# A change to a kernel

A Trainium2 kernel in raw Bass. Each change is traced through the code before it is run; then its result is given, and at the end why.

## The inputs

From the reference program:

~~~python
D_MODEL = 1024
BATCH = 1
SEQ = 256
DEPTH = 2
N_MIXERS = 4
N_HEADS = 8
HEAD_DIM = D_MODEL // N_HEADS
ROPE_THETA = 10000.0
Q_BLOCK = 128
HG_CHUNK = 64
DA_HALF = HEAD_DIM // 2
NSA_GROUPS = 2
NSA_HPG = N_HEADS // NSA_GROUPS
CMP_BLOCK = 32
CMP_STRIDE = 16
SLC_BLOCK = 64
SLC_TOPK = 16
WINDOW = 512
NSA_Q_BLOCK = 64
D_FF = 2816
N_EXPERTS = 8
TOP_K = 2
D_FF_EXPERT = 3584
MOE_BLOCK = 128
LN_EPS = 1e-5
NEG = -1e30
FORCE = 1e9
DEEPNORM_ALPHA = (2 * DEPTH) ** 0.25
DEEPNORM_BETA = (8 * DEPTH) ** -0.25
N_A_LAYERS = DEPTH // 2
N_B_LAYERS = DEPTH - N_A_LAYERS
CONV_WIDTH = 31
N_HEADS_2 = 16
HEAD_DIM_2 = D_MODEL // N_HEADS_2
D_FF_2 = 4 * D_MODEL
D_PLE = 256
EPS = 1e-6
NEG_BIG = -1e30
_drawn_inputs = setup_inputs
def setup_inputs(seed=0):
    out = dict(first_inputs(seed))
    for name, value in second_inputs(seed + 1).items():
        if name != "x":
            out[name + "_2"] = value
    return out
def setup_inputs(seed=0):
    import zlib
    import numpy as np
    out = dict(_drawn_inputs(seed))
    spreads = {}
    factors = {'hg_lb': 8.0,
     'hg_norm_g': 8.0,
     'da_norm_g': 8.0,
     'mix_norm_2': 3.388,
     'conv_b_pw1_2': 8.0,
     'conv_b_dw_2': 4.07,
     'conv_ln_g_2': 3.149,
     'conv_ln_b_2': 8.0,
     'conv_b_pw2_2': 2.697,
     'kv_norm_2': 6.17,
     'ple_norm_2': 8.0}
    for name, (base, spread) in spreads.items():
        noise = np.random.default_rng([zlib.crc32(name.encode()), seed]).standard_normal(out[name].shape)
        drawn = base * np.exp(spread * noise) if base else spread * noise
        out[name] = __import__('jax').numpy.asarray(drawn.astype(out[name].dtype))
    for name, factor in factors.items():
        out[name] = (out[name] * factor).astype(out[name].dtype)
    return out
~~~

## The kernel

This version passes the check below. Parts that the changes do not touch are left out, as marked.

~~~python
import math
from contextlib import ExitStack
import numpy as np
import concourse.bass as bass
from concourse import mybir
P = 128
D = 1024
SEQ = 256
NB = SEQ // P
KT = D // P
NH = 8
DEPTH = 2
W = 512
HALF = W // 2
D_FF, D_FFE = 2816, 3584
# ... lines 16 to 48 left out
BLOCKS = [(b, q) for b in range(NB) for q in range(2)]
# ... lines 50 to 90 left out
        self.halves = []
# ... lines 92 to 102 left out
    def use(self, chunk, part, told=None):
# ... lines 104 to 142 left out
def _program(nc, t, ctx):
# ... lines 144 to 147 left out
    acc = ctx.enter_context(nc.psum_tensor("acc", [P, 4, W], F32))
    up = ctx.enter_context(nc.psum_tensor("up", [P, 2, W], F32))
# ... lines 150 to 155 left out
    xTh, xTl = xT[:, 0], xT[:, 1]
# ... lines 157 to 163 left out
    hTh = sb("hTh", [P, 2, W], F32R)
    hTl = sb("hTl", [P, 2, W], F32R)
# ... lines 166 to 191 left out
    gs = lam[:, 260:261]
# ... lines 193 to 232 left out
    give_banks = [acc[:, 2, :], acc[:, 3, :], up[:, 0, :], up[:, 1, :]]
# ... lines 234 to 246 left out
    yeh, yel = xTh[:, :, P:2 * P], xTl[:, :, P:2 * P]
    pick = arena[:, 2, 0:2 * P].rearrange("p (b n) -> p b n", b=NB)
    give = arena[:, 2, 2 * P:4 * P].rearrange("p (b n) -> p b n", b=NB)
    pickT = hTl[:, 1, 0:2 * P]
# ... lines 251 to 307 left out
    EU = D_FFE // W
# ... lines 309 to 312 left out
    LAST = NE - 1
# ... lines 314 to 319 left out
    def late(at):
        return lambda per, plus: at(per, plus - STORED * per)
# ... lines 322 to 333 left out
    after = []
# ... lines 335 to 361 left out
        for t0 in OWN_BANKS:
# ... lines 363 to 368 left out
    s_lo = sem("s_lo")
    s_used = sem("s_used")
    s_Th = sem("s_Th")
# ... lines 372 to 392 left out
    s_Te = sem("s_Te")
# ... lines 394 to 410 left out
    moe = {n: sem(f"moe_{n}") for n in ("picked", "given", "gath", "xgh", "xg", "turned", "pickT", "gate", "up", "act", "st", "T", "Th", "Te",
                                      "hi", "lo", "used", "down", "yeh", "yel", "give", "added", "row", "row_f", "row_no", "fetched",
# ... lines 413 to 436 left out
    def hidden(u, tile, tokens=slice(0, SEQ)):
        if u == 7:
            return [a[:, tile, tokens] for a in (xTh, xTl)]
        at = tile % 2 * SEQ
        return [a[:, tile // 2, at + tokens.start:at + tokens.stop] for a in (hTh, hTl)]
    def hidden_pair(u, x):
        if u == 7:
            return [flat(a[:, 2 * x:2 * x + 2, :]) for a in (xTh, xTl)]
        return [a[:, x, :] for a in (hTh, hTl)]
    def hidden_banks(x):
        return (up, tp)[x]
    hidden_no = lambda i, u, x: 14 * i + 2 * (u - 1) + x + 1
# ... lines 449 to 454 stand in the diff
    H_CV, H_F, H_G, H_Q, H_FIN = 0, (1, 4), (2, 5), 3, 6
    A_HG, A_FF, A_DA = 0, NB, 2 * NB
    A_PW2 = 3 * NB
    A_F0, A_O1, A_F1 = 4 * NB, 5 * NB, 6 * NB
    @block.sync
    def _(sp):
        ld = lambda out, in_, s: sp.dma_start(out, in_).then_inc(s, 16)
        kp = lambda w: w.rearrange("(k p) n -> p k n", p=P)
        def wait_part(c, part):
            if RING <= c < c_after or c >= c_after + RING:
                before = (c - RING, part)
                sp.wait_ge(s_lo, (pl.halves.index(before) if before in pl.halves else pl.last_half[c - RING]) + 1)
        PART = [slice(0, 4), slice(4, 8)]
        PART_ROWS = [slice(0, D // 2), slice(D // 2, D)]
# ... lines 469 to 472 left out
        def pair_chunk(c, wa, wb, col):
            for part in range(2):
                wait_part(c, part)
                for m, w in enumerate((wa, wb)):
# ... lines 477 to 483 left out
        for i, c in enumerate(HG_CHUNKS):
            if i == 0:
                for k, n, ready in ((0, 2, s_first), (2, 2, s_second), (4, 4, w_ready[0][1])):
                    ld(ring_k(c_hg)[:, k:k + n, :], kp(t["hg_w_in"][k * P:(k + n) * P, c * W:(c + 1) * W]), ready)
# ... lines 488 to 516 left out
        def load_half(at, t_, p, w, k, cols_, n, waits=True):
# ... lines 518 to 525 left out
        def load_down(at, t_, p, w, u):
            for part in (1, 0) if u == 0 else (0, 1):
                load_half(at, t_, p + part, w, u * W + part * HALF, slice(0, D), 2, waits=u > 0 or part == 1)
# ... lines 529 to 538 left out
        sp.wait_ge(s_lo, before_moe)
# ... lines 540 to 577 left out
        for b in range(NB):
            for q, ready in enumerate((s_finA, s_finD)):
                sp.wait_ge(ready, b + 1)
# ... lines 581 to 584 left out
    def _(pool):
# ... lines 586 to 596 left out
        with nc.allow_non_contiguous_dma(reason="small parameters"):
# ... lines 598 to 613 left out
            for i, s in enumerate(((t["ln_g"][0, 1], t["ln_b"][0, 1]), (t["ln_g"][1, 0], t["ln_b"][1, 0]),
# ... lines 615 to 619 left out
                if i == 1:
                    pool.wait_ge(at_og, NH * NB)
                    for x, a in enumerate((t["mix_norm_2"][0], t["mix_norm_2"][1], t["kv_norm_2"], t["ffn_norm_2"][0],
                                           t["ffn_norm_2"][1], t["ple_norm_2"][0], t["ple_norm_2"][1], t["conv_b_dw_2"][0],
                                           t["conv_ln_g_2"][0], t["conv_ln_b_2"][0])):
                        pool.dma_start(vec_rows[x * KT:(x + 1) * KT, :], a.rearrange("(k p) -> k p", p=P)).then_inc(s_rowform, 16)
# ... lines 626 to 712 left out
    def _(act):
# ... lines 714 to 720 left out
        def copy_turn(t_, out, in_):
            act.wait_ge(s_T, t_ + 1)
            f(out, in_, ACT.Copy).then_inc(s_Te, 1)
# ... lines 724 to 729 left out
        def split(n=1):
            nonlocal nsplit
            for _ in range(n):
# ... lines 733 to 735 left out
                c, part = pl.halves[q]
                if q == 0:
                    act.wait_ge(s_first, 16)
                    f(wh[:, 0, 0:D], raw_half(0)[:, 0:D], ACT.Copy).then_inc(s_qh, 1)
                    act.wait_ge(s_second, 16)
                    f(wh[:, 0, D:2 * D], raw_half(0)[:, D:2 * D], ACT.Copy).then_inc(s_hi, 1)
                    nsplit += 1
                    continue
                else:
                    act.wait_ge(w_ready[c % RING][part], pl.part_ready[c, part])
                if q >= SPLITS and not before_moe <= q < before_moe + SPLITS:
                    told, count = pl.told[q - SPLITS]
                    act.wait_ge(told_by[told], count)
                f(wh[:, q % SPLITS, :], raw_half(q), ACT.Copy).then_inc(s_hi, 1)
                nsplit += 1
# ... lines 751 to 756 stand in the diff
                tt = t0 + x
                dst = hi[:, 4 * q:4 * q + 4, b * P:(b + 1) * P]
                src = bank_of(tt).rearrange("p (k n) -> p k n", k=4)
                if gain is None:
                    turn_hi(tt, dst, src)
                else:
                    act.wait_ge(s_T, tt + 1)
# ... lines 764 to 769 stand in the diff
        def step_copy_halves(tt, chunk, b, scale=1.0):
            act.wait_ge(s_T, tt + 1)
            src = tp[:, tt % 2, :].rearrange("p (k n) -> p k n", k=4)
            for c, r in enumerate(HALF_ROWS):
                ins = f(qz[c][r, 4 * chunk:4 * chunk + 4, b * P:(b + 1) * P], src[r], ACT.Copy, scale=scale)
            ins.then_inc(s_Te, 1)
        acts = [0]
        def step_act(g, out, in_, func, **kw):
# ... lines 778 to 801 left out
        def ple_out(n):
            act.wait_ge(s_pp, n + 1)
            f(p_out[:, n % 4 * W:(n % 4 + 1) * W], (acc[:, 0, :], acc[:, 1, :], up[:, 1, :], acc[:, 0, :])[n] if n < 4 else acc[:, n - 4, :],
              ACT.Copy).then_inc(s_ppe, 1)
# ... lines 806 to 810 left out
        def row_roots(stage):
            for b in range(NB):
                act.wait_ge(s_sq, NB * stage + b + 1)
                f(sc[:, b, 1:2], sc[:, b, 2:3], ACT.Sqrt, scale=1.0 / D, bias=RMS_BIAS).then_inc(s_rt, 1)
# ... lines 815 to 823 left out
        for i, c in enumerate(HG_CHUNKS):
# ... lines 825 to 842 left out
            if i == 6:
                act.wait_ge(s_lbA, 1 + NB)
                f(lf_first[0], lf[:, :, 0:HALF], ACT.Copy).then_inc(hg_fh, 1)
# ... lines 846 to 855 left out
            if i == 3:
                act.wait_ge(s_big, 16)
                for b in range(NB):
                    f(lev[b][:, :, :], big[:, H_LEV + (1 - b) * P:H_LEV + (1 - b) * P + 2 * W].rearrange("p (a n) -> p a n", a=2),
                      ACT.Copy).then_inc(hg_lev, 1)
        act.wait_ge(s_lbA, 1 + 2 * NB)
        act.wait_ge(s_up, g_hg + 8 * NB)
        for n in range(NH * NB + 3):
            if n == 1:
                f(lfh[:, :, HALF:W], lf[:, :, HALF:W], ACT.Copy).then_inc(hg_fh, 1)
            elif 2 <= n < 2 + NB:
                f(lfh[:, n - 2, W:D], lf[:, n - 2, W:D], ACT.Copy).then_inc(hg_fh, 1)
# ... lines 868 to 871 left out
            if 3 <= n < NH * NB + 3:
# ... lines 873 to 875 left out
                if b == 0:
                    f(hgX, hg_cross, ACT.Copy).then_inc(hg_x, 1)
# ... lines 878 to 880 left out
        f(rs[:, :, :], ss[:, :, :], ACT.Sqrt, scale=1.0 / P, bias=LN_BIAS).then_inc(s_hn, 1)
# ... lines 882 to 884 left out
        def mlp(g0, ts, gate, width, down_halves, scale=None, after_turns=None, by_block=False):
            for u in range(len(ts) // NB):
# ... lines 887 to 897 left out
                for b in range(NB):
                    tt = ts[NB * u + b]
# ... lines 900 to 906 left out
        for w, w_hi in ((wr, wrh), (wf, wfh)):
            f(w_hi[:, :, :], w[:, :, :], ACT.Copy).then_inc(s_wh, 1)
# ... lines 909 to 913 left out
        for c in range(6):
# ... lines 915 to 921 left out
            if c == 1:
                act.wait_ge(s_cst, 16)
                for part, src in ((ident_r, ident), (mask_r, causal[:, P:2 * P])):
                    f(part, src, ACT.Copy).then_inc(at_mask, 1)
# ... lines 926 to 935 left out
        for n in range(NA + 3):
            if n < NA:
                exps(n, n % NB, 0, pair_bank(n), 4)
            if 1 <= n <= NA:
# ... lines 940 to 942 left out
                f(half[:, m % 2, 0:w], tp[:, m % 2, 0:w], ACT.Copy).then_inc(at_Te, 1)
# ... lines 944 to 950 left out
        f(rs[:, :, :], ss[:, :, :], ACT.Sqrt, scale=1.0 / P, bias=LN_BIAS).then_inc(s_hn, 1)
        act.wait_ge(s_pT, 1)
        for i in range(DEPTH):
            f(half[:, i, :], up[:, i, :], ACT.Copy).then_inc(s_pTe, 1)
# ... lines 955 to 965 left out
        def split_half(at, t_, p):
            x = half_no(t_, p)
            act.wait_ge(m_ready[x % RAW], at(PASS // RAW * 16, 16 * (x // RAW + 1)))
            if x >= SPLITS:
# ... lines 970 to 973 left out
                act.wait_ge(moe[freed_by], at({"used": 3 * EU}.get(freed_by, EU), n) if x >= FIRST else n)
            f(wh[:, x % SPLITS, :], raw[:, x % RAW, :], ACT.Copy).then_inc(moe["hi"], 1)
        def gathered(at, q):
            act.wait_ge(moe["gath"], at(2, q + 1))
            f(xgh[:, 4 * q:4 * q + 4, :], acc[:, 2 + q, :].rearrange("p (k n) -> p k n", k=4), ACT.Copy).then_inc(moe["xgh"], 1)
        def turned_hidden(at, t_):
            act.wait_ge(moe["T"], at(EU, t_))
            f(hTh[:, 0, :], tp[:, 0, :], ACT.Copy).then_inc(moe["Th"], 1)
        def gate_act(at, t_):
            act.wait_ge(moe["gate"], at(EU, t_ + 1))
            wait_count(act, moe["st"], at(EU, t_))
            f(half[:, 0, :], up[:, 0, :], ACT.Silu).then_inc(moe["act"], 1)
        def store_out(at):
            act.wait_ge(moe["down"], at(EU, EU))
            f(out_rows, flat(acc[:, 0:2, :]), ACT.Copy).then_inc(moe["out"], 1)
        def expert_out(at):
            act.wait_ge(moe["down"], at(EU, EU))
            f(yeh, acc[:, 0:2, :].rearrange("p a (k n) -> p (a k) n", n=P), ACT.Copy, scale=gs[:, 0:1]).then_inc(moe["yeh"], 1)
        def expert(at, before, following, stores=False, gives=True):
            for t_ in range(1, EU + 1):
                if t_ < EU or following is not None:
                    split_half(at, t_, 2)
                    if t_ == 1 and before is not None:
                        (store_out if stores else expert_out)(before)
                    split_half(at, t_, 3)
                down = 4 if t_ < EU or following is not None else 0
                if not down:
# ... lines 1001 to 1003 left out
                if down:
                    split_half(at, t_, 4)
                    gate_act(at, t_)
                if t_ == 3 and before is None:
                    f(y, h[:, :, :], ACT.Copy, scale=ALPHA).then_inc(s_y, 1)
                if t_ == 5 and gives:
                    act.wait_ge(moe["turned"], late(at)(1, 1))
                    f(pickT, tp[:, 1, 0:2 * P], ACT.Copy)
                    f(gs[:, :], tp[:, 1, 2 * P:2 * P + 1], ACT.Copy).then_inc(moe["pickT"], 1)
                if down:
                    split_half(at, t_, 5)
                for q in range(2):
                    if t_ == EU - 1 and following is not None:
                        if q == 0:
                            act.wait_ge(moe["up"], at(EU, EU))
                        gathered(following, q)
                    if t_ < EU - 1 or following is not None:
# ... lines 1021 to 1024 left out
        f(vecs[:, :, :], tp[:, 0, 0:10 * KT].rearrange("p (a k) -> p a k", k=KT), ACT.Copy).then_inc(s_vecs, 1)
        f(wdw[:, :, :], tp[:, 1, 0:KT * CONV].rearrange("p (k j) -> p k j", j=CONV), ACT.Copy).then_inc(s_vecs, 1)
# ... lines 1027 to 1044 left out
        with act.If(n_extra > 0):
            with act.Fori(0, n_extra) as j:
                expert(counter(j, LAST), counter(j, LAST - 1), counter(j, NE))
        expert(counter(n_extra, LAST), counter(n_extra, LAST - 1), None)
        last_split = len(pl.halves)
        final = counter(n_extra, LAST)
        warm_up(ACT.Sqrt)
        act.wait_ge(moe["down"], final(EU, EU - 1))
# ... lines 1053 to 1059 stand in the diff
            ple_out(n)
        to_channels(T_cv, 0, places=BLOCK[0])
        ple_out(7)
        norm_root(1)
        to_channels(T_cv, 0, places=BLOCK[1])
        mean_squares(H_CV)
        row_roots(H_CV)
        split(1)
# ... lines 1068 to 1071 left out
        def diagonals(xs):
            for x in xs:
# ... lines 1074 to 1077 left out
                f(diag[:, x % DIAGS, :], ident, ACT.Copy, scale=wdw[:, CV_PE[x // CONV], x % CONV:x % CONV + 1]).then_inc(cv_diag, 1)
# ... lines 1079 to 1101 left out
        for x, (b, q) in enumerate(COLUMNS):
                tt = T_cn + x
                if x >= 2:
                    act.wait_ge(s_Te, tt - 1)
                act.wait_ge(s_T, tt + 1)
                for k in range(4 * q, 4 * q + 4):
                    kk = slice((k % 4) * P, (k % 4 + 1) * P)
                    ins = f(stage[:, tt % 2, kk], bank_of(tt)[:, kk], ACT.Silu,
                            scale=rowcols[:, 1, k:k + 1], bias=rowcols[:, 2, k:k + 1])
# ... lines 1111 to 1116 stand in the diff
                to_channels(d["T_q"], 2, COLUMNS, range(2, 4))
                mean_squares(H_Q)
                row_roots(H_Q)
                split(1)
                for c in range(4):
                    split()
                    if c == 1:
                        act.wait_ge(s_ncz, 1)
                        act.wait_ge(f_L, 1)
                        f(few[0:NH2, :], acc[0:NH2, 3, 0:SEQ], ACT.Copy).then_inc(s_few, 1)
                    if 1 <= c <= 2:
                        for b in range(NB):
                            tt = d["t_kv"][NB * (c - 1) + b]
                            act.wait_ge(s_T, tt + 1)
                            for z in kz:
                                ins = f(z[:, 4 * (c - 1):4 * c, b * P:(b + 1) * P],
                                        tp[:, tt % 2, :].rearrange("p (k n) -> p k n", k=4), ACT.Copy)
                            ins.then_inc(s_Te, 1)
                    if c == 2:
                        act.wait_ge(f_D, 1)
                        link(f(fx[:, 1], fx[:, 0], ACT.Abs))
                        link(f(fx[:, 1], fx[:, 1], ACT.Exp, scale=-1.0))
# ... lines 1139 to 1144 left out
                f(ncT[0:NH2, :], acc[0:NH2, 1, 0:SEQ], ACT.Copy, scale=-1.0).then_inc(f_ct, 1)
                act.wait_ge(f_ct, 1)
                act.wait_ge(s_Te, d["t_kv"][3] + 1)
# ... lines 1148 to 1159 left out
                for n in range(NA + 2):
                    if n < NA:
                        exps(n, n % NB, NA, at_s[:, n % 2], 2)
                    if 1 <= n <= NA:
# ... lines 1164 to 1166 left out
                        f(half[:, m % 2, 0:w], tp[:, m % 2, 0:w], ACT.Copy).then_inc(at_Te, 1)
# ... lines 1168 to 1176 left out
            hidden_freed = lambda u, x: pl.told[pl.halves.index((d["c_f"] + 2 * (u - 1) + 1, 1 if u == 1 else x))]
            def activated(u, x):
                g = d["g_ff"] + NB * u + x
                act.wait_ge(s_st, g - 1)
                step_act(g, half[:, x, :].rearrange("p (a n) -> p a n", a=2), hidden_banks(x)[:, :, SEQ:W], ACT.Copy)
            def squared(u, x):
# ... lines 1183 to 1186 left out
                f(hidden_pair(u, x)[0], stage[:, x, :], ACT.Copy).then_inc(s_hid_hi, 1)
# ... lines 1188 to 1192 left out
            for b in range(NB):
                tt = d["t_ff"][b]
# ... lines 1195 to 1217 left out
            for c in range(2):
# ... lines 1219 to 1223 left out
                for b in range(NB):
                    if c == 0 and b == 1:
                        split()
                    if i == 1 and c == 1 and b == 1:
                        for n in range(2):
                            act.wait_ge(s_up, d["g_p"] + 4 + n)
                            cols_ = slice(n * HALF, (n + 1) * HALF)
                            f(half[:, b, cols_], (up[:, b, 0:HALF], acc[:, 0, 0:HALF])[n], ACT.Sigmoid, scale=row_scale[b]).then_inc(s_act, 1)
# ... lines 1232 to 1241 left out
        for b in range(NB):
# ... lines 1243 to 1247 left out
            f(sc[:, b, 1:2], sc[:, b, 5:6], ACT.Sqrt, scale=1.0 / D, bias=sc[:, b, 6:7]).then_inc(s_rt, 1)
        act.wait_ge(s_fin0, 1)
        for b in range(NB):
            act.wait_ge(s_r, NB * H_FIN + b + 1)
            f(o[:, b, 0:W], o[:, b, 0:W], ACT.Copy, scale=row_scale[b]).then_inc(s_finA, 1)
    @block.vector
    def _(dve):
        V = nc.vector
# ... lines 1256 to 1333 left out
        def split(n=1):
            nonlocal nsplit
            for _ in range(n):
# ... lines 1337 to 1339 left out
                if q == 0:
                    for x, ready, done in ((0, s_qh, s_ql), (D, s_hi, s_lo)):
                        dve.wait_ge(ready, 1)
                        V.tensor_tensor(wl[:, 0, x:x + D], raw_half(0)[:, x:x + D], wh[:, 0, x:x + D].bitcast(F32),
                                        ALU.subtract).then_inc(done, 1)
# ... lines 1345 to 1347 left out
                V.tensor_tensor(wl[:, q % SPLITS, :], raw_half(q), wh[:, q % SPLITS, :].bitcast(F32),
                                ALU.subtract).then_inc(s_lo, 1)
                nsplit += 1
        turned = 0
        def wait_turn():
            nonlocal turned
            turned += 1
            dve.wait_ge(s_Th, turned)
        def turn_lo(out, hi, in_):
            wait_turn()
            V.tensor_tensor(out, in_, hi.bitcast(F32), ALU.subtract).then_inc(s_Te, 1)
        def to_channels(t0, gain=None, src=None, order=BLOCKS, places=range(2 * NB), parts=(xTh, xTl)):
            for i in places:
                b, q = order[i]
                tt = t0 + i
# ... lines 1363 to 1367 left out
                else:
# ... lines 1369 to 1372 left out
                    ins.then_inc(s_Te, 1)
        dve.sem_inc(moe["lo"], RAW)
        dve.sem_inc(moe["added"], 4)
# ... lines 1376 to 1382 left out
        def scaled(n):
            j, b = n // NB, n % NB
            dve.wait_ge(hg_e, n + 1)
            if n == 0:
                dve.wait_ge(s_Te, T_hgo)
# ... lines 1388 to 1398 left out
        for i, c in enumerate(HG_CHUNKS):
# ... lines 1400 to 1428 left out
            if i == 2:
# ... lines 1430 to 1434 left out
                V.tensor_tensor(lb_diag, ident.unsqueeze(1).broadcast_to([P, KT, P]),
                                e3[:, 3, :].unsqueeze(2).broadcast_to([P, KT, P]), ALU.mult).then_inc(lb_D, 1)
            if i < 7:
                split()
            if i == 0:
# ... lines 1440 to 1444 left out
                V.tensor_tensor(e3[:, 0:3, :], e3[:, 0:3, :], e3[:, 3:4, :].broadcast_to([P, 3, KT]), ALU.subtract).then_inc(s_lbD, 1)
# ... lines 1446 to 1449 left out
            elif i == 6:
                dve.wait_ge(hg_fh, 1)
                V.tensor_tensor(lf_first[1], lf[:, :, 0:HALF], lf_first[0].bitcast(F32), ALU.subtract).then_inc(hg_fl, 1)
        for n in range(NH * NB + 3):
            if 1 <= n < 2 + NB:
                dve.wait_ge(hg_fh, n + 1)
                at = (slice(0, NB), slice(HALF, W)) if n == 1 else (n - 2, slice(W, D))
                V.tensor_tensor(lfl[:, at[0], at[1]], lf[:, at[0], at[1]], lfh[:, at[0], at[1]].bitcast(F32),
                                ALU.subtract).then_inc(hg_fl, 1)
# ... lines 1459 to 1489 left out
        def mlp(g0, ts, width, off, down_halves, scale=None, after_turns=None, by_block=False):
            for u in range(len(ts) // NB):
                if u > 0 or not by_block:
                    split()
                for b in range(NB):
# ... lines 1495 to 1498 left out
                    if u >= 1:
                        dve.wait_ge(s_T, ts[s - NB] + 1)
# ... lines 1501 to 1528 left out
        for w, w_hi, w_lo in ((wr, wrh, wrl), (wf, wfh, wfl)):
            V.tensor_tensor(w_lo[:, :, :], w[:, :, :], w_hi[:, :, :].bitcast(F32), ALU.subtract).then_inc(s_wl, 1)
# ... lines 1531 to 1621 left out
        for mx, r, oh, src in ((m1, r1, one1, L), (m2, r2, one2, w1)):
            link(V.tensor_reduce(mx, src, AX.X, ALU.max))
            if oh is one2:
                V.tensor_tensor(d21, m1, m2, ALU.subtract).then_inc(s_gap, 1)
# ... lines 1626 to 1641 left out
        def split_half(at, t_, p):
            x = half_no(t_, p)
            dve.wait_ge(moe["hi"], at(PASS, x + 1))
            V.tensor_tensor(wl[:, x % SPLITS, :], raw[:, x % RAW, :], wh[:, x % SPLITS, :].bitcast(F32),
                            ALU.subtract).then_inc(moe["lo"], 1)
# ... lines 1647 to 1650 left out
        def weigh(column):
            for b in range(NB):
                ins = V.tensor_scalar(give[:, b, :], iota, slot[:, b, column], gate[:, b, column], ALU.is_equal, ALU.mult)
            ins.then_inc(moe["given"], 1)
        def gathered(at, q):
            dve.wait_ge(moe["xgh"], at(2, q + 1))
            V.tensor_tensor(xgl[:, 4 * q:4 * q + 4, :], acc[:, 2 + q, :].rearrange("p (k n) -> p k n", k=4),
                            xgh[:, 4 * q:4 * q + 4, :].bitcast(F32), ALU.subtract).then_inc(moe["xg"], 1)
        def turned_hidden(at, t_):
            dve.wait_ge(moe["Th"], at(EU, t_))
            V.tensor_tensor(hTl[:, 0, :], tp[:, 0, :], hTh[:, 0, :].bitcast(F32), ALU.subtract).then_inc(moe["Te"], 1)
        def gate_times_up(at, t_):
            dve.wait_ge(moe["act"], at(EU, t_ + 1))
            dve.wait_ge(moe["up"], at(EU, t_ + 1))
            V.tensor_tensor(stage[:, 0, :], half[:, 0, :], up[:, 1, :], ALU.mult).then_inc(moe["st"], 1)
        def expert_out(at):
# ... lines 1667 to 1672 stand in the diff
            yb = y[:, n // 2, (n % 2) * W:(n % 2 + 1) * W]
            V.tensor_tensor(yb, yb, bank, ALU.add).then_inc(moe["added"], 1)
        def fold(x, before):
            c, b = x // NB, x % NB
            dve.wait_ge(moe["added"], late(before)(4, 8 if x else 4))
            if x >= NB:
                dve.wait_ge(moe["folded"], x - 1)
# ... lines 1680 to 1682 left out
        def expert(at, before, following, column, by_dma=False, stores=False, gives=True, own=None):
            for t_ in range(1, EU + 1):
                adds = before is not None and not stores and t_ in (3, 4)
                if t_ < EU or following is not None:
                    for p in (2, 3):
                        split_half(at, t_, p)
                        if p == 2 and t_ == 1 and before is not None and not stores:
                            expert_out(before)
# ... lines 1691 to 1699 left out
                        if p == 2 and t_ == 5 and following is not None:
                            if gives:
                                dve.wait_ge(moe["turned"], late(at)(1, 1))
# ... lines 1703 to 1705 left out
                down = 4 if t_ < EU or following is not None else 0
                if not down:
                    split_half(at, t_, 0)
                turned_hidden(at, t_)
                if down:
                    split_half(at, t_, 4)
                split_half(at, t_, down + 1)
# ... lines 1713 to 1715 left out
                if t_ == EU - 1 and following is not None:
# ... lines 1717 to 1720 left out
                elif t_ < EU or following is not None:
                    gate_times_up(at, t_)
                    if t_ < EU - 1 or following is not None:
# ... lines 1724 to 1726 left out
        choose(slice(0, 1))
# ... lines 1728 to 1738 left out
        expert(start, None, counter(0, 1), slice(1, 2), by_dma=True, gives=False)
# ... lines 1740 to 1742 left out
        expert(counter(0, STORED), counter(0, STORED - 1), counter(0, LAST), slice(LAST, NE), by_dma=True, stores=True,
               own=slice(STORED, LAST))
        dve.wait_ge(s_rd, 1)
        n_extra = dve.value_load(extra_i[0:1, 1 + MAX_EXTRA:2 + MAX_EXTRA], min_val=0, max_val=MAX_EXTRA)
        with dve.If(n_extra > 0):
            with dve.Fori(0, n_extra) as j:
                expert(counter(j, LAST), counter(j, LAST - 1), counter(j, NE), bass.ds(j + NE, 1))
        final = counter(n_extra, LAST)
# ... lines 1751 to 1757 stand in the diff
        dve.wait_ge(s_vecs, 2)
        def add_second():
            for n in range(2, 4):
                add(final, n, give_banks[n])
            dve.wait_ge(moe["added"], late(final)(4, 8))
        dve.wait_ge(moe["added"], late(final)(4, 6))
        layer_norm(y, turned=T_cv, between=add_second, gain=0, halves=True)
# ... lines 1765 to 1776 left out
        for s in range(8):
# ... lines 1778 to 1794 left out
            if b == NB - 1:
                if c < 3:
                    split()
                if c >= 2:
                    dve.wait_ge(s_Te, t_cv[1] + 1)
# ... lines 1800 to 1802 left out
        dve.wait_ge(s_Te, t_cv[5] + 1)
# ... lines 1804 to 1814 left out
        for b in range(NB):
            r = inverse_root(b, NB - 1 - b)
            link(V.tensor_scalar(ctm[:, b, :], (tp, up)[b][:, :, :].rearrange("p a n -> p (a n)"), mv[:, b, 0:1], r,
                                 ALU.subtract, ALU.mult))
            dve.sem_inc(s_Te, 2)
# ... lines 1820 to 1831 left out
        for i, d in enumerate(after):
# ... lines 1833 to 1933 left out
            def low(u, x):
                hi, lo = hidden_pair(u, x)
                dve.wait_ge(s_st, d["g_ff"] + NB * u + x + 1)
                dve.wait_ge(s_hid_hi, hidden_no(i, u, x))
                V.tensor_tensor(lo, stage[:, x, :], hi.bitcast(F32), ALU.subtract).then_inc(s_hid, 1)
# ... lines 1939 to 2024 left out
    def _(pe):
        mm = nc.tensor.matmul
        def turn_bank(tt):
            if tt >= 2:
                pe.wait_ge(s_Te, tt - 1)
# ... lines 2030 to 2034 left out
        def turn_place(t0, src, x, order=BLOCKS):
            b, q = order[x]
            tt = t0 + x
# ... lines 2038 to 2053 left out
        def few_columns(n, w_hi, w_lo, done, bank=up[:, 0, :]):
# ... lines 2055 to 2065 left out
        def low(q):
            return lambda: pe.wait_ge(s_lo, q + 1)
        def half_products(out, b, w, part, start=True, second=None, first_block=None, before_low=None):
            hi, lo = (a[:, :, b * P:(b + 1) * P] for a in (xTh, xTl)) if b > 0 or first_block is None else first_block
            for k in range(4):
                if k == 2 and second is not None:
                    second()
                x = 4 * part + k
                mm(out, hi[:, x, :], w[0][:, k, :], start=start and x == 0, stop=False)
                mm(out, lo[:, x, :], w[0][:, k, :], start=False, stop=False)
            if before_low is not None:
                before_low()
            for k in range(4):
                x = 4 * part + k
                ins = mm(out, hi[:, x, :], w[1][:, k, :], start=False, stop=x == KT - 1)
            return ins
        def turn_step(g, tt, nk, bank=None):
            pe.wait_ge(s_st, g + 1)
            if bank is None:
                turn_bank(tt)
                bank = tp[:, tt % 2, :]
# ... lines 2087 to 2089 left out
        def xT_ready(b, t0):
            pe.wait_ge(s_Te, t0 + 2 * b + 2)
        def xT_part(t0, order, b, part):
            pe.wait_ge(s_Te, t0 + order.index((b, part)) + 1)
        def unit(g0, c, t0, behind=None, order=BLOCKS, middle=None, bank_read=None, first_block=None, last_by_half=False):
            for part in range(2):
# ... lines 2096 to 2100 left out
                for b in range(NB):
                    g = g0 + NB * c + b
                    if c == 0 and t0 is not None:
                        xT_part(t0, order, b, part)
# ... lines 2105 to 2109 left out
                    if last_by_half and b == NB - 1:
                        for n, bank in enumerate((up[:, g % 2, 0:HALF], acc[:, 0, 0:HALF])):
                            ins = half_products(bank, b, [a[:, :, n * HALF:(n + 1) * HALF] for a in w], part)
# ... lines 2113 to 2115 left out
                    ins = half_products(up[:, g % 2, :], b, w, part,
                                        second=(lambda: pe.wait_ge(s_lo, 1)) if q == 0 and b == 0 else None, first_block=first_block,
                                        before_low=low(q) if q > 0 and b == 0 else None)
# ... lines 2119 to 2123 left out
                    ins.then_inc(s_used, 1)
                    if behind is not None:
                        behind(c - 1)
        def unit_by_block(g0, t0, enter, first_block=None):
            halves = [next_half(4) for _ in range(2)]
            for b in range(NB):
                g = g0 + b
# ... lines 2131 to 2142 stand in the diff
                        ins.then_inc(s_used, 1)
        def project(g0, ts, chunks, t0, nk, enter=None, order=BLOCKS, middle=None, before_last=None, bank_read=None,
                    first_block=None, last_by_half=False):
            def behind(c):
                for b in range(NB):
                    s = NB * c + b
                    if s >= 0 and ts[s] is not None:
                        turn_step(g0 + s, ts[s], nk)
            for c in range(chunks):
                if c == 0 and enter is not None:
                    unit_by_block(g0, t0, enter, first_block)
                else:
                    unit(g0, c, t0, behind, order, None if middle is None else middle(c), bank_read, first_block,
# ... lines 2156 to 2159 left out
        def residual(scale, blocks=range(NB)):
            for b in blocks:
                for n in range(2):
                    mm(acc[:, 2 * b + n, :], scale, h[:, b, n * W:(n + 1) * W], start=True, stop=False)
        def out_product(t0, inside_last=None, order=BLOCKS, start=False):
            for part in range(2):
                q, w = next_half(4)
                pe.wait_ge(s_hi, q + 1)
                for b in range(NB):
                    xT_part(t0, order, b, part)
                    for x in range(4 * part, 4 * part + 4):
                        mm(acc[:, 2 * b, :], xTh[:, x, b * P:(b + 1) * P], w[0][:, x % 4, :], start=start and x == 0, stop=False)
                        mm(acc[:, 2 * b, :], xTl[:, x, b * P:(b + 1) * P], w[0][:, x % 4, :], start=False, stop=False)
                pe.wait_ge(s_lo, q + 1)
                for b in range(NB):
                    for x in range(4 * part, 4 * part + 4):
                        ins = mm(acc[:, 2 * b, :], xTh[:, x, b * P:(b + 1) * P], w[1][:, x % 4, :], start=False, stop=x == KT - 1)
                ins.then_inc(s_used, 1)
            halves = [next_half(4) for _ in range(2)]
            for b in range(NB):
                for part, (q, w) in enumerate(halves):
                    pe.wait_ge(s_hi, q + 1)
                    ins = half_products(acc[:, 2 * b + 1, :], b, w, part, start,
                                        second=inside_last if (b, part) == (NB - 1, 0) else None, before_low=low(q))
                    if part == 1:
                        ins.then_inc(s_acc, 1)
                    elif b == NB - 1:
                        ins.then_inc(s_used, 1)
        def mlp(g0, ts, t0, tiles, down_halves, enter=None, order=BLOCKS, before_last=None, inside_last=None):
# ... lines 2189 to 2203 stand in the diff
                    for n in range(2):
                        ins = mm(acc[:, 2 * b + n, :], hTh[:, b, t_], w[1][:, k, n * W:(n + 1) * W], start=False,
                                 stop=u == units - 1 and x == down_halves - 1 and k == 1)
                return ins
            def turns(u):
                for b in range(NB):
                    turn_step(g0 + NB * u + b, ts[NB * u + b], tiles)
            for u in range(units + 1):
                if u == 0 and enter is not None:
                    unit_by_block(g0, t0, enter)
                elif u < units:
                    unit(g0, u, t0, behind=turns if u == 1 else None, order=order)
                if 1 <= u < units:
                    for x in range(down_halves):
                        q, w = next_half(2)
                        pe.wait_ge(s_hi, q + 1)
                        for b in range(NB):
                            ins = down(u - 1, b, q, w, x, x == 0)
# ... lines 2222 to 2226 left out
            halves = [next_half(2) for _ in range(down_halves)]
            for b in range(NB):
                for x, (q, w) in enumerate(halves):
                    pe.wait_ge(s_hi, q + 1)
                    ins = down(units - 1, b, q, w, x, x == 0, inside_last if b == 1 and x == 0 else None)
# ... lines 2232 to 2237 left out
        def bound_turn(part):
            if part == 1:
                pe.wait_ge(s_lb, 16)
                nc.tensor.transpose(acc[:, 0, 0:3 * KT], lb_rows, ident[0:3 * KT, 0:3 * KT]).then_inc(lb_T, 1)
# ... lines 2242 to 2248 left out
        def levels(n):
# ... lines 2250 to 2252 left out
            for q in range(2):
                for i, part in enumerate(parts):
# ... lines 2255 to 2261 left out
        pe.wait_ge(s_Te, T_hgo)
# ... lines 2263 to 2343 left out
        def first_da(part):
            if part == 1:
                pe.wait_ge(s_Te, T_dao)
# ... lines 2347 to 2392 left out
        pe.wait_ge(s_Te, T_moe + 4)
# ... lines 2394 to 2402 left out
        both = tot.rearrange("p b n -> p (b n)")
# ... lines 2404 to 2434 left out
        def gate_up(at, t_, i, part, experts=None):
# ... lines 2436 to 2448 left out
        def gate_products(at, t_, experts=None):
            wait_count(pe, moe["act"], at(EU, t_))
# ... lines 2451 to 2455 left out
        def turn_hidden(at, t_):
            pe.wait_ge(moe["st"], at(EU, t_))
            wait_count(pe, moe["Te"], at(EU, t_ - 1))
# ... lines 2459 to 2461 left out
        def down_products(at, t_, p, before, stores):
            pe.wait_ge(moe["Th"], at(EU, t_))
            if t_ == 1 and before is not None:
                if stores:
                    pe.wait_ge(moe["out"], before(1, 1))
                else:
                    pe.wait_ge(moe["yel"], late(before)(1, 1))
            for part in range(2):
                w_hi, w_lo = high_ready(at, t_, p + part, 2)
                places = [(k, n, slice((2 * part + k) * P, (2 * part + k + 1) * P), slice(n * W, (n + 1) * W))
                          for k in range(2) for n in range(2)]
                for k, n, t_k, c_ in places:
                    mm(acc[:, n, :], hTh[:, 0, t_k], w_hi[:, k, c_], start=t_ == 1 and part == 0 and k == 0, stop=False)
                if part == 0:
                    pe.wait_ge(moe["Te"], at(EU, t_))
                for k, n, t_k, c_ in places:
                    mm(acc[:, n, :], hTl[:, 0, t_k], w_hi[:, k, c_], start=False, stop=False)
                low_ready(at, t_, p + part)
                for k, n, t_k, c_ in places:
                    ins = mm(acc[:, n, :], hTh[:, 0, t_k], w_lo[:, k, c_], start=False, stop=t_ == EU and part == 1 and k == 1)
                ins.then_inc(moe["down" if part else "used"], 1)
        def give_back(at, b, banks):
            pe.wait_ge(moe["pickT"], late(at)(1, 1))
            for n, bank in enumerate(banks):
                mm(bank, pickT[:, b * P:(b + 1) * P], yeh[:, 4 * n:4 * n + 4, :], start=True, stop=False)
                mm(bank, pickT[:, b * P:(b + 1) * P], yel[:, 4 * n:4 * n + 4, :], start=False, stop=True).then_inc(moe["give"], 1)
        def turn_choice(at):
            pe.wait_ge(moe["given"], late(at)(1, 1))
            for b in range(NB):
                nc.tensor.transpose(tp[:, 1, b * P:(b + 1) * P], pick[:, b, :], ident)
            for b in range(NB):
                ins = mm(tp[:, 1, 2 * P:2 * P + 1], give[:, b, :], ones[:, 0:1], start=(b == 0), stop=(b == NB - 1))
            ins.then_inc(moe["turned"], 1)
        def expert(at, before, following, by_dma=False, stores=False, gives=True):
            for t_ in range(1, EU + 1):
                if t_ < EU or following is not None:
                    gate_products(at, t_, following if t_ == EU else None)
                turn_hidden(at, t_)
                if t_ < EU or following is not None:
# ... lines 2501 to 2503 left out
                if t_ == EU - 1 and by_dma:
                    turn_fetched(following)
                down_products(at, t_, 4 if t_ < EU or following is not None else 0, before, stores)
                if t_ in (2, 3) and before is not None and not stores:
                    if t_ == 3:
                        pe.wait_ge(moe["added"], late(before)(4, 6))
                    give_back(before, t_ - 2, give_banks[0:2])
                if t_ == 4 and gives:
                    turn_choice(at)
                if t_ == 5 and following is not None and not by_dma:
                    pe.wait_ge(moe["added"], late(before)(4, 8))
# ... lines 2515 to 2522 left out
        expert(counter(0, STORED), counter(0, STORED - 1), counter(0, LAST), by_dma=True, stores=True)
        pe.wait_ge(s_rd, 1)
        n_extra = pe.value_load(extra_i[0:1, 1 + MAX_EXTRA:2 + MAX_EXTRA], min_val=0, max_val=MAX_EXTRA)
        with pe.If(n_extra > 0):
            with pe.Fori(0, n_extra) as j:
                expert(counter(j, LAST), counter(j, LAST - 1), counter(j, NE))
        final = counter(n_extra, LAST)
# ... lines 2530 to 2538 stand in the diff
            for x in places:
                rows_ready(stage)(x)
                turn_place(t0, h, x, order)
        def enter_cv(b, part):
            if part == 0:
                if b == 0:
                    for n in range(2):
                        ple_product(1, 0, n, acc[:, n, :])
                    pe.wait_ge(moe["added"], late(final)(4, 5))
                    ple_product(1, 1, 0, acc[:, 2, :])
                turn_ready(T_cv, H_CV, BLOCK[b])
# ... lines 2550 to 2556 stand in the diff
            k = CV_PE[i]
            for j in range(CONV):
                x = CONV * i + j
                pe.wait_ge(cv_diag, x + 1)
                mm(acc[:, i, 0:SEQ], diag[:, x % DIAGS, :], uT[:, k, j:j + SEQ], start=(j == 0),
                   stop=(j == CONV - 1)).then_inc(cv_tap, 1)
        def first_taps():
            pe.wait_ge(s_Te, t_cv[3] + 1)
            taps(0)
        project(g_cv, t_cv, 4, T_cv, 2, enter_cv, before_last=first_taps, bank_read=lambda g: pe.wait_ge(cv_n, g - 1 - g_cv))
        pe.wait_ge(s_Te, t_cv[5] + 1)
        taps(1)
        pe.wait_ge(s_Te, T_cback)
# ... lines 2570 to 2573 left out
        for b in range(NB):
            for q in range(2):
                tt = T_cback + 2 * b + q
                own_bank(T_cback, 2 * b + q)
                for k in range(4):
                    ins = nc.tensor.transpose(bank_of(tt)[:, k * P:(k + 1) * P], cT[:, 4 * q + k, b * P:(b + 1) * P], ident)
                ins.then_inc(s_T, 1)
        residual(ident)
        for x, (b, q) in enumerate(COLUMNS):
# ... lines 2583 to 2585 left out
        for i, d in enumerate(after):
            if i == 1:
# ... lines 2588 to 2623 left out
                def fox_scores(n, j, b):
                    if b == 0 and j % 4 == 0:
                        pe.wait_ge(s_Te, d["t_q"][1 if j == 0 else 3] + 1)
# ... lines 2627 to 2649 left out
            def hidden_unit(u):
                for part in range(2):
                    q, w = next_half(4)
                    pe.wait_ge(s_hi, q + 1)
                    for tile in range(4):
# ... lines 2655 to 2663 left out
                        if tile == 0:
                            pe.wait_ge(s_lo, q + 1)
# ... lines 2666 to 2675 left out
            def down(u, b, q, w, x, inside=None):
                if u == 0 and x == 0:
                    pe.wait_ge(s_Te, d["t_ff"][b] + 1)
# ... lines 2679 to 2691 left out
                pe.wait_ge(s_lo, q + 1)
# ... lines 2693 to 2707 left out
            halves = [next_half(2) for _ in range(2)]
# ... lines 2709 to 2747 left out
~~~

## The check

Each version is built for the chip and then run in the instruction-level simulator with its race detector on. The run must end, and the outputs must be finite and agree with the reference within bounds. A version can fail by a data race, a semaphore race, a deadlock, NaN or inf, wrong values, a read of memory that it has not written, or a refusal by the build. The simulator fills memory that was never written with NaN and refuses most reads of bytes that still belong to an earlier tile.

## Change 1, to the kernel above

~~~diff
--- before.py
+++ after.py
@@ -449,6 +449,9 @@
     def raw_half(q):
         c, part = pl.halves[q]
         return ring[:, c % RING, part * (CH // 2):(part + 1) * (CH // 2)]
+    high_no = {}
+    def count_high(tt):
+        high_no[tt] = len(high_no) + 1
     block = ctx.enter_context(nc.Block())
     N_HGO, N_LN0, N_LN1, N_DAO, N_LN2 = (NB * i for i in range(5))
     N_CB, N_O, N_FIN = 5 * NB, 6 * NB, 7 * NB
@@ -751,6 +754,7 @@
         def turn_hi(tt, out, in_, **kw):
             act.wait_ge(s_T, tt + 1)
             f(out, in_, ACT.Copy, **kw).then_inc(s_Th, 1)
+            count_high(tt)
         def to_channels(t0, gain=None, order=BLOCKS, places=range(2 * NB), hi=xTh):
             for x in places:
                 b, q = order[x]
@@ -764,6 +768,7 @@
                     for k in range(4):
                         ins = f(dst[:, k, :], src[:, k, :], ACT.Copy, scale=cols[:, gain, 4 * q + k:4 * q + k + 1])
                     ins.then_inc(s_Th, 1)
+                    count_high(tt)
         def step_copy(tt, dst, chunk, b, nk=4):
             copy_turn(tt, dst[:, nk * chunk:nk * chunk + nk, b * P:(b + 1) * P],
                       tp[:, tt % 2, 0:nk * P].rearrange("p (k n) -> p k n", k=nk))
@@ -1053,7 +1058,10 @@
         split(1)
         act.wait_ge(moe["used"], final(3 * EU, 3 * EU))
         split(1)
-        expert_out(final)
+        act.wait_ge(moe["down"], final(EU, EU))
+        for n in range(2):
+            ks = slice(4 * n, 4 * n + 4)
+            f(yeh[:, ks, :], acc[:, n, :].rearrange("p (k n) -> p k n", n=P), ACT.Copy, scale=gs[:, 0:1]).then_inc(moe["yeh"], 1)
         act.wait_ge(s_vecs, 2)
         norm_root(0)
         for n in range(4, 7):
@@ -1111,6 +1119,7 @@
                 link(ins)
                 f(xTh[:, 4 * q:4 * q + 4, b * P:(b + 1) * P], stage[:, tt % 2, :].rearrange("p (k n) -> p k n", k=4),
                   ACT.Copy).then_inc(s_Th, 1)
+                count_high(tt)
         split(2)
         for i, d in enumerate(after):
             if i == 1:
@@ -1667,6 +1676,12 @@
             dve.wait_ge(moe["yeh"], late(at)(1, 1))
             V.scalar_tensor_tensor(yel, acc[:, 0:2, :].rearrange("p a (k n) -> p (a k) n", n=P), gs[:, 0:1], yeh.bitcast(F32),
                                    ALU.mult, ALU.subtract).then_inc(moe["yel"], 1)
+        def last_out():
+            for n in range(2):
+                dve.wait_ge(moe["yeh"], late(final)(1, n + 1))
+                ks = slice(4 * n, 4 * n + 4)
+                V.scalar_tensor_tensor(yel[:, ks, :], acc[:, n, :].rearrange("p (k n) -> p k n", n=P), gs[:, 0:1],
+                                       yeh[:, ks, :].bitcast(F32), ALU.mult, ALU.subtract).then_inc(moe["yel"], 1)
         def add(at, n, bank):
             dve.wait_ge(moe["give"], late(at)(4, n + 1))
             dve.wait_ge(moe["added"], late(at)(4, n + 1))
@@ -1751,7 +1766,7 @@
         expert(final, counter(n_extra, LAST - 1), None, None)
         last_split = len(pl.halves)
         split(2)
-        expert_out(final)
+        last_out()
         dve.wait_ge(moe["folded"], 2 * NB)
         for n in range(2):
             add(final, n, give_banks[n])
@@ -2131,12 +2146,23 @@
                 enter(b, 0)
                 if g >= 2:
                     pe.wait_ge(s_st, g - 1)
+                out = up[:, g % 2, :]
+                rows_hi, rows_lo = ([a[:, :, b * P:(b + 1) * P] for a in (xTh, xTl)] if b > 0 or first_block is None
+                                    else first_block)
                 for part, (q, w) in enumerate(halves):
-                    if part == 1:
-                        enter(b, 1)
                     pe.wait_ge(s_hi, q + 1)
+                    pe.wait_ge(s_Th, high_no[t0 + BLOCKS.index((b, part))])
+                    for x in range(4 * part, 4 * part + 4):
+                        mm(out, rows_hi[:, x, :], w[0][:, x % 4, :], start=x == 0, stop=False)
+                for part, (q, w) in enumerate(halves):
+                    pe.wait_ge(s_lo, q + 1)
+                    for x in range(4 * part, 4 * part + 4):
+                        mm(out, rows_hi[:, x, :], w[1][:, x % 4, :], start=False, stop=False)
+                enter(b, 1)
+                for part, (q, w) in enumerate(halves):
                     xT_part(t0, BLOCKS, b, part)
-                    ins = half_products(up[:, g % 2, :], b, w, part, first_block=first_block, before_low=low(q))
+                    for x in range(4 * part, 4 * part + 4):
+                        ins = mm(out, rows_lo[:, x, :], w[0][:, x % 4, :], start=False, stop=x == KT - 1)
                     if part == 1:
                         ins.then_inc(s_up, 1)
                     elif b == NB - 1:
@@ -2189,15 +2215,16 @@
             units = len(ts) // NB
             def down(u, b, q, w, x, ready, inside=None):
                 if ready:
-                    pe.wait_ge(s_Te, ts[NB * u + b] + 1)
-                for k in range(2):
-                    if k == 1 and inside is not None:
-                        inside()
-                    t_ = slice((2 * x + k) * P, (2 * x + k + 1) * P)
-                    for n in range(2):
-                        c_ = slice(n * W, (n + 1) * W)
-                        for part in (hTh, hTl):
-                            mm(acc[:, 2 * b + n, :], part[:, b, t_], w[0][:, k, c_], start=False, stop=False)
+                    pe.wait_ge(s_Th, high_no[ts[NB * u + b]])
+                for part in (hTh, hTl):
+                    if ready and part is hTl:
+                        pe.wait_ge(s_Te, ts[NB * u + b] + 1)
+                    for k in range(2):
+                        if k == 1 and part is hTh and inside is not None:
+                            inside()
+                        t_ = slice((2 * x + k) * P, (2 * x + k + 1) * P)
+                        for n in range(2):
+                            mm(acc[:, 2 * b + n, :], part[:, b, t_], w[0][:, k, n * W:(n + 1) * W], start=False, stop=False)
                 pe.wait_ge(s_lo, q + 1)
                 for k in range(2):
                     t_ = slice((2 * x + k) * P, (2 * x + k + 1) * P)
@@ -2530,9 +2557,16 @@
         expert(final, counter(n_extra, LAST - 1), None)
         pe.wait_ge(moe["added"], late(final)(4, 4))
         keep_busy(acc[:, 3, :], 9)
-        pe.wait_ge(moe["yel"], late(final)(1, 1))
+        pe.wait_ge(moe["pickT"], late(final)(1, 1))
+        for n in range(2):
+            pe.wait_ge(moe["yeh"], late(final)(1, n + 1))
+            for b in range(NB):
+                mm(give_banks[2 * b + n], pickT[:, b * P:(b + 1) * P], yeh[:, 4 * n:4 * n + 4, :], start=True, stop=False)
         for b in range(NB):
-            give_back(final, b, give_banks[2 * b:2 * b + 2])
+            for n in range(2):
+                pe.wait_ge(moe["yel"], late(final)(1, n + 1))
+                mm(give_banks[2 * b + n], pickT[:, b * P:(b + 1) * P], yel[:, 4 * n:4 * n + 4, :], start=False,
+                   stop=True).then_inc(moe["give"], 1)
         def rows_ready(stage):
             return lambda x: pe.wait_ge(s_h, 2 * NB * stage + x + 1)
         def turn_ready(t0, stage, places, order=BLOCKS):
@@ -2550,7 +2584,9 @@
                 if b == 0:
                     pe.wait_ge(moe["added"], late(final)(4, 6))
                     ple_product(1, 1, 1, acc[:, 3, :])
+                    pe.wait_ge(moe["added"], late(final)(4, 7))
                 else:
+                    pe.wait_ge(moe["added"], late(final)(4, 8))
                     pe.wait_ge(s_ppe, 8)
                     keep_busy(acc[:, 3, :], 5)
         def taps(i):
~~~

### Trace

1. Hunks in order.
 - `high_no`/`count_high`: a Python dict from turn number to the count of `s_Th`.
 - Scalar engine: `turn_hi`, the gain path of `to_channels`, and the `COLUMNS` loop each record a count. No instruction is added.
 - Scalar engine tail: `expert_out(final)` becomes two copies, acc bank n to `yeh[:, 4n:4n+4]`, each adding 1 to `moe["yeh"]`.
 - Vector engine: `last_out` makes two `yel` halves and adds 1 to `moe["yel"]` each.
 - PE `unit_by_block`: high rows times w_hi for both parts, then high rows times w_lo, then `enter(b, 1)`, then low rows. New waits on `s_Th`.
 - PE `mlp.down`: hTh products for both k before hTl products, with an `s_Th` wait first.
 - PE final give-back: high products as each `yeh` half arrives, low products after.
 - `enter_cv`: two new waits on `moe["added"]`, 7 and 8.

2. Does `high_no[tt]` equal the value of `s_Th` after that turn? Each printed `then_inc(s_Th, 1)` has a `count_high` beside it: `turn_hi`, the four-copy gain path (one increment on the last copy), and the `COLUMNS` loop. One engine makes all these increments. The Trainium skill's PSUM page calls the ScalarE queue strict FIFO, so count n means turns 1 to n are copied. The vector engine's `turned += 1; dve.wait_ge(s_Th, turned)` relies on the same sequence. The expert loop uses `moe["Th"]`, so `Fori` trips do not disturb the count. Other increments in left-out lines cannot be ruled out from the printed text.

3. Is the dict filled before the PE body reads it? The scalar body precedes the PE body in the text. T_cv is turned with `places=BLOCK[0]`, then `BLOCK[1]`, which gives four entries. The PE asks for `t0 + BLOCKS.index((b, part))`, indices 0 to 3. The keys match.

4. `yeh` values. Let Y be `late(final)(1, 0)`. The copies bring the count to Y+1 and Y+2. `last_out` waits Y+1, then Y+2; the PE does the same. Earlier experts whose output is not stored raise it by one each, and the printed later code has no further `yeh` wait, so the doubled final increment upsets nothing printed. `yel` likewise ends at Y+2. In `last_out`, `final` is a closure name, bound at `final = counter(n_extra, LAST)` before the call.

5. Shapes. `acc[:, n, :]` is 512 wide and becomes 4 x 128; `yeh[:, ks, :]` and `yel[:, ks, :]` are 4 x 128. `scalar_tensor_tensor` takes one PSUM tensor plus SBUF `yeh` and the pointer scalar `gs`; that satisfies the one-PSUM-input limit. The PE's moving operand is 4 x 128 = 512 columns, one bank.

6. Bank conflicts there? While the vector engine reads acc 0 (n=0), the scalar engine reads acc 1: different banks. The vector engine reads acc 1 only after Y+2, when the scalar engine is done. The PE writes give_banks, which are acc 2, acc 3, up 0 and up 1, and the keep-busy products on acc 3 precede on the same engine. Are up 0 and up 1 free? `turn_hidden` for t_=EU waited on `moe["st"]`, and `st` follows the reads of up 0 (by `act`) and of up 1. Closed. acc 2 and 3 are covered by `added` 4.

7. Accumulation. High pass order: n=0 to banks acc 2, up 0; n=1 to acc 3, up 1; each with `start=True` in its own bank. The low pass order is b0n0, b0n1, b1n0, b1n1 with `give` incremented each, so `give` n+1 still means bank `give_banks[n]`, which `add(final, n, give_banks[n])` needs. `pickT` is waited before the first product.

8. acc 0 and acc 1 are rewritten by `ple_product(1, 0, n, acc[:, n, :])`. The PE has by then waited `yel` Y+2, so both halves have been read. Later overwrites of yeh's place (block 1 of xTh) by `to_channels` follow `s_T` of a transpose issued after all the give-back matmuls, and matmuls complete in order. Closed.

9. `unit_by_block`, accumulation: `start=x == 0` only on the first high product of part 0; the last low product x=7 has stop. All eight x get hi·w_hi, hi·w_lo, lo·w_hi: the same three products as before. `rows_hi[:, x, :]` is indexed as in `half_products`. For b=1 the part 0 increment of `s_used` falls after the last read of both w parts of that half; `s_up` falls after part 1. Slots are not released early.

10. Earlier writing of the up bank is the real risk: high products no longer wait for `s_Te`, which had implied the vector engine had gone past earlier reads. For cv, up 0 and up 1 hold give results until `add(final, 2)` and `add(final, 3)`. The new waits say `added` 7 in b=0 and 8 in b=1. `added` n+5 follows add n, since the initial credit is 4, so 7 covers up 0 and 8 covers up 1. With `up[:, g % 2, :]`, b=0 must be bank 0, thus g_cv even. Units come in pairs (`NB * c + b`), which agrees, though the definition of g_cv is left out.

11. Do those waits close a cycle? PE at b=0 has already issued the block 0 transposes and all ple products when it waits 7. `add_second` needs `give` 3 and 4, already issued. Low copies of block 0 need `s_Th`, from the scalar engine, whose `ple_out(4..6)` inputs precede on the PE. For b=1, 8 comes from the same `add_second`, and `ple_out(7)` needs the product before the 7 wait. No cycle.

12. Could `s_lo` for both halves, waited before `enter(b, 1)`, block? In cv both halves are split on the scalar engine (`split(1)` twice) and on the vector engine (`split(2)`) before the give-back, and `enter_cv` does nothing for part 1. For the other by-block callers the enter functions are left out; if one turned part 1 inside `enter(b, 1)`, the high wait would come first. The printed enter turns whole blocks at part 0.

13. Could a turn bank of T_cv be the up bank now written while its low part is still read? Block 1 is turned after block 0's product occupies up, which makes tp the consistent place for these turns. `bank_of` is left out; not settled further.

14. `down`: ready only for x=0; high wait `high_no[ts[...]]`, low wait `s_Te` before hTl. An x=1 would follow on the same queue. `inside`, where given, still runs once, with `part is hTh`. Each of k, n, part is multiplied once, then w_lo after `s_lo`. These groups already had start by `residual` or earlier. The low rows are thus never read before written.

15. Weighing. No fault follows from the printed lines. The riskiest new access is the high product into up 0 in cv before the low copies; `pe.wait_ge(moe["added"], late(final)(4, 7))` closes it. What remains open is the left-out enter functions, `bank_of` and the parity of g_cv: a bank race or a cycle there would be the likeliest failure. The forecast is a pass.

Verdict before the run: it passes the check (chance of passing: 75 in 100).

### Result

The version passed the check.

## Why change 1 passed

A near version failed with a data race:

~~~text
PsumBankConflict: PSUM bank conflict (core 0): PE WRITE(up) and the earlier DVE READ(up) both use PSUM bank 4, partitions 0-31, and nothing orders them: the earlier instruction is DVE instruction #1042 and engine PE is only synchronized with DVE instructions through #1041.
Prior Instruction I-6747 : DVE TensorTensor wait:S[moe_added]>=R[DVE_tmp_6743] out=[dt.float32@arena_set+1024:[[10240, 128], [1, 512]]] in=[dt.float32@arena_set+1024:[[10240, 128], [1, 512]], dt.float32@up_set:[[1024, 128], [1, 512]]] op=AluOpType.add  update:S[moe_added]++1
[cut]
~~~

From that version to this one:

~~~diff
--- before.py
+++ after.py
@@ -2585,5 +2585,7 @@
                     pe.wait_ge(moe["added"], late(final)(4, 6))
                     ple_product(1, 1, 1, acc[:, 3, :])
+                    pe.wait_ge(moe["added"], late(final)(4, 7))
                 else:
+                    pe.wait_ge(moe["added"], late(final)(4, 8))
                     pe.wait_ge(s_ppe, 8)
                     keep_busy(acc[:, 3, :], 5)
~~~

The riskiest place is `up[:, 0, :]`, bank 4. The new `unit_by_block` starts its high products after `pe.wait_ge(s_Th, high_no[...])`, a scalar-engine count. The older order waited `xT_part`, a count of `s_Te` raised by the vector engine, before any product. That wait now stands behind the high products.

Meanwhile `add_second` may still be adding `give_banks[2]`, which is `up[:, 0, :]`, into `y`. Nothing in the scalar engine's count says that this add has finished.

In the near version the message names exactly this pair: a PE write of `up` and DVE instruction #1042, an add that reads `up` and updates `moe_added`, with PE synchronized only through #1041. Its `y` offset of 1024 fits n=2.

The passing version adds `pe.wait_ge(moe["added"], late(final)(4, 7))`. The code's `dve.sem_inc(moe["added"], 4)` gives a credit of 4, so 7 means adds 0, 1 and 2 are complete. The count of 8 covers add 3, which reads `up[:, 1, :]`. No run shows a conflict without the 8 alone.

The rule, from the Trainium skill's PSUM page and the message, is that two engines must be ordered on a bank and quadrant, whichever bytes they touch.

On a chip. No chip run of this version is shown, and a pass in the simulator leaves that open.

The trace in hindsight. The forecast was right. Step 10 decided it: it saw that the `s_Te` wait no longer came first, and counted 7 for bank `up` 0 and 8 for `up` 1. The near run confirms the need for the wait on `up` 0. The pass settles, for the simulator, the doubts left in steps 2, 10, 12 and 13: other increments of `s_Th`, the parity of `g_cv`, the left-out enter functions and `bank_of`. Those steps rested on left-out lines. The message's bank 4 also fits an even `g_cv`. Whether the wait for 8 is needed on its own was not run.

To carry over. When a matmul that overwrites a PSUM bank is moved ahead of a wait on one engine's count, find which other engine's read of that bank the old wait had also ordered, and check that a new wait covers that read.
